# A change to a kernel

A Trainium2 kernel in raw Bass. Each change is traced through the code before it is run; then its result is given, and at the end why.

## The inputs

From the reference program:

~~~python
D_MODEL = 2048
BATCH = 1
SEQ = 256
DEPTH = 1
PLE_DIM = 256
EPS = 1e-6
GM_CHUNK = 128
GM_GROUP_DIM = 128
GM_GROUPS = D_MODEL // 256
GM_WIDTH = GM_GROUPS * GM_GROUP_DIM
DN_HEAD_DIM = 128
DN_HEADS = D_MODEL // DN_HEAD_DIM
DN_WIDTH = DN_HEADS * DN_HEAD_DIM
DN_CONV = 4
DN_CHUNK = 64
D_FF = ((-(-(8 * D_MODEL) // 3) + 255) // 256) * 256
IN_SIZES = (2 * GM_WIDTH, 3 * DN_WIDTH, DN_WIDTH, DN_HEADS, DN_HEADS, 2 * D_MODEL)
IN_WIDTH = sum(IN_SIZES)
IN_SPLIT_POINTS = tuple(int(c) for c in np.cumsum(IN_SIZES)[:-1])
kernel_name = "hybrid_gmlp_gated_deltanet_block"
~~~

The reference program's inputs, by name, type and shape:

~~~text
x: float32 [1, 256, 2048]
p: float32 [1, 1, 256, 256]
norm_mix: float32 [1, 2048]
w_in: float32 [1, 2048, 14368]
gm_v_norm: float32 [1, 1024]
gm_w_s: float32 [1, 8, 128, 128]
gm_b_s: float32 [1, 8, 128]
dn_conv_w: float32 [1, 4, 6144]
dn_a_log: float32 [1, 16]
dn_dt_bias: float32 [1, 16]
dn_out_norm: float32 [1, 128]
w_branch_a: float32 [1, 1024, 2048]
w_branch_b: float32 [1, 2048, 2048]
w_out: float32 [1, 2048, 2048]
norm_ffn: float32 [1, 2048]
w_gate_up: float32 [1, 2048, 11264]
w_down: float32 [1, 5632, 2048]
ple_norm: float32 [1, 2048]
w_ple_gate: float32 [1, 2048, 2048]
w_ple_proj: float32 [1, 256, 2048]
norm_final: float32 [2048]
~~~

## The kernel

This version passes the check below. Parts that the changes do not touch are left out, as marked.

~~~python
import numpy as np
import concourse.bass as bass
from concourse import mybir
F32 = mybir.dt.float32
F32R = mybir.dt.float32r
ACT = mybir.ActivationFunctionType
ALU = mybir.AluOpType
ds = bass.ds
P = 128
SEQ = 256
D = 2048
TILES = SEQ // P
KD = D // P
HEADS = 16
GROUP = 4
NGROUPS = HEADS // GROUP
GM = 1024
GMT = GM // P
FF = 5632
KF = FF // P
PLE = 256
COLS = 512
HALF_K = 2
RING = 4
LEAD = 3
EPS = 1e-6
BIG = 1e30
HID = D // P // HALF_K
HGM = GM // P // HALF_K
HFF = KF // HALF_K
NB = D // COLS
FB = FF // COLS
BLK_U, BLK_V, BLK_Q, BLK_K, BLK_DV, BLK_Z, BLK_GA, BLK_GB = 0, 2, 4, 8, 12, 16, 20, 24
C_MIX, C_FFN, C_PLE, C_FIN, C_GMV, C_DNO, C_CONV = 0, 16, 32, 48, 64, 72, 73
NCOL = C_CONV + 4 * 48
PLAN = [("qkv", 4, 3 * HID, (2, 1)), ("uv", 1, 4 * HID, (2, 2)), ("z", 2, 2 * HID, (1, 1)),
# ... lines 37 to 44 left out
TOTAL = _h
def half_of(phase, i, n):
    return H0[phase] + PER[phase] * i + n
def use_of(phase, i, buf, n):
    base, per = U0[phase]
    return base[buf] + per[buf] * i + n
def build(nc, win, wba, wa, wb, wo, wgu, wd, wpg, wpp, xT_d, pT_d, cols_d, hv_d, gmw_d, gmb_d, out_d):
    scratch_m = nc.dram_tensor("inv_in", (4, 8, 32, 32), F32, kind="Internal").ap()
    scratch_x = nc.dram_tensor("inv_out", (2, 4, 8, 32, 32), F32, kind="Internal").ap()
    cursor = [(nc.sbuf_base + 63) // 64 * 64]
    def at(name, shape, dt, offset=None):
        size = int(np.prod(shape[1:])) * 4
        if offset is None:
            offset = cursor[0]
            cursor[0] += (size + 31) // 32 * 32
        return nc.alloc_sbuf_tensor_at(name, shape, dt, offset=offset)
    def sem(name):
        return nc.alloc_semaphore(name)
# ... lines 63 to 70 left out
    def shared(name, shape, dt, kib):
        return at(name, shape, dt, offset=region + int(kib * 1024))
    oT = shared("oT", [P, HEADS, SEQ], F32, 0)
    conv = [shared(f"conv_{c}", [P, GROUP, SEQ], F32, 16 + 4 * n) for n, c in enumerate("qkv")]
    qn = shared("qn", [P, GROUP, SEQ], F32, 28)
    kn = shared("kn", [P, GROUP, SEQ], F32, 32)
    vbeta = shared("vbeta", [P, 8, P], F32, 36)
    kbeg = shared("kbeg", [P, GROUP, P], F32, 40)
    ktail = shared("ktail", [P, GROUP, P], F32, 42)
    qdec = shared("qdec", [P, GROUP, P], F32, 44)
    negm = shared("negm", [P, 8, P], F32, 46)
    qkT = shared("qkT", [P, 8, P], F32, 50)
    inv = shared("inv", [P, 8, P], F32, 54)
    invT = shared("invT", [P, 8, P], F32, 58)
    blk_m = shared("blk_m", [32, 32, 32], F32, 62)
    blk_x = shared("blk_x", [32, 32, 32], F32, 66)
    blk_t = shared("blk_t", [32, 32, 32], F32, 70)
    vnew = shared("vnew", [P, 8, P], F32, 74)
    p32 = shared("p32", [P, 8, 32], F32, 78)
    p64 = shared("p64", [64, 8, 64], F32, 79)
# ... lines 91 to 95 left out
    gmb = shared("gmb", [P, GMT, P], F32, 66)
    ytmp = shared("ytmp", [P, GMT, SEQ], F32, 16)
    wba_sb = shared("wba_sb", [P, KD, 48], F32, 62)
    g1 = shared("g1", [48, SEQ], F32, 66)
    g2 = shared("g2", [48, SEQ], F32, 67)
    praw = shared("praw", [P, PLE // P, SEQ], F32, 70)
    mask_m = shared("mask_m", [P, P], F32, 85)
    mask_q = shared("mask_q", [P, P], F32, 85.5)
    bg = shared("bg", [80, SEQ], F32, 86)
    ident = shared("ident", [P, P], F32, 87)
# ... lines 106 to 116 left out
    R = at("R", [P, SEQ], F32)
# ... lines 118 to 121 left out
    length = at("length", [P, 3, 8], F32)
# ... lines 123 to 131 left out
    acc = [nc.alloc_psum_tensor(f"acc{n}", [P, 2, COLS], F32) for n in range(2)]
    ps = [nc.alloc_psum_tensor(f"ps{n}", [P, 2, COLS], F32) for n in range(2)]
    psf = [x[:].rearrange("p a n -> p (a n)") for x in ps]
    def heads(flat, width):
        return flat.rearrange("p (h n) -> p h n", n=width)
    accv = [heads(a[:].rearrange("p a n -> p (a n)"), SEQ) for a in acc]
    psv = [heads(x, SEQ) for x in psf]
    psq = [heads(x, P) for x in psf]
# ... lines 140 to 143 left out
    pool_step, waits_carried = sem("pool_step"), sem("waits_carried")
    consts_made, wba_scaled = sem("consts_made"), sem("wba_scaled")
    sq_added, sq_summed, mean_inv, r_done = sem("sq_added"), sem("sq_summed"), sem("mean_inv"), sem("r_done")
    x0_gain, x0_sq, x0_hi, x0_lo = sem("x0_gain"), sem("x0_sq"), sem("x0_hi"), sem("x0_lo")
# ... lines 148 to 150 left out
    pre_done, conv_mac, conv_done, conv_silu = sem("pre_done"), sem("conv_mac"), sem("conv_done"), sem("conv_silu")
    convv_silu = sem("convv_silu")
    qk_sq, sel_done, g_out = sem("qk_sq"), sem("sel_done"), sem("g_out")
    qk_len, qk_mean, qk_inv, qk_root, qk_diag, qk_rows = (sem("qk_len"), sem("qk_mean"), sem("qk_inv"), sem("qk_root"),
                                                          sem("qk_diag"), sem("qk_rows"))
    qk_normed, diff_done, decay_done, qdec_done = sem("qk_normed"), sem("diff_done"), sem("decay_done"), sem("qdec_done")
    gram_m_out, gram_q_out, negm_done, qkT_done = sem("gram_m_out"), sem("gram_q_out"), sem("negm_done"), sem("qkT_done")
    kT_out, vT_out, k_scaled, v_scaled = sem("kT_out"), sem("vT_out"), sem("k_scaled"), sem("v_scaled")
    m_stored, m_in, x_inv, x_stored, invT_placed, inv_zero = (sem("m_stored"), sem("m_in"), sem("x_inv"), sem("x_stored"),
                                                           sem("invT_placed"), sem("inv_zero"))
    merge_out, merge_act, merge_dve = sem("merge_out"), sem("merge_act"), sem("merge_dve")
    delta_out, delta_act, delta_dve = sem("delta_out"), sem("delta_act"), sem("delta_dve")
    o_len, o_mean, o_root, o_diag, o_rows, ps_free = (sem("o_len"), sem("o_mean"), sem("o_root"), sem("o_diag"), sem("o_rows"),
                                                      sem("ps_free"))
    o_gained, inv_placed = sem("o_gained"), sem("inv_placed")
    gm_masked, v_gelu, v_mean, v_root, v_normed = sem("gm_masked"), sem("v_gelu"), sem("v_mean"), sem("v_root"), sem("v_normed")
    u_scaled, u_gelu, sv_out, sv_biased, ya_dve, ya_hi, ya_lo = (sem("u_scaled"), sem("u_gelu"), sem("sv_out"), sem("sv_biased"),
                                                               sem("ya_dve"), sem("ya_hi"), sem("ya_lo"))
# ... lines 169 to 195 left out
    def use_half(pe, phase, i, n, buf, first, last, kt0, xhi, xlo, rows=False):
# ... lines 197 to 220 left out
    def acc_full(eng, phase, i, end):
        eng.wait_ge(half_used, half_of(phase, i, end))
    def carry_wait(eng):
        eng.sem_inc(waits_carried, 1)
    def bc(ap, n):
        return ap.unsqueeze(2).to_broadcast([ap.shape[0], ap.shape[1], n])
    def over(r, n):
        return r.unsqueeze(1).to_broadcast([r.shape[0], n, r.shape[1]])
    def piece(ap, j):
        return ap[:, 2 * j:2 * j + 2]
    def tiles(ap, blk, j):
        return ap[:, ds(4 * blk + 2 * j, 2)]
    with nc.Block() as block:
# ... lines 234 to 241 left out
            def w_in_block(phase, i, blk, n0, skip=0):
                for n in range(skip, HID):
                    load_half(sp, win, (blk * HID + n) * P, half_of(phase, i, n0 + n), n0 + n)
# ... lines 245 to 288 left out
        def _(pool):
            g = nc.gpsimd
            def chain(ins, value):
                ins.then_inc(pool_step, 1)
                pool.wait_ge(pool_step, value)
# ... lines 294 to 303 left out
            g.memset(bg[:], 0.0).then_inc(consts_made, 1)
            g.memset(pre[:, :, 0:4], 0.0).then_inc(consts_made, 1)
            chain(g.memset(sqsum[:], 0.0), 4)
            for c in range(4):
                pool.wait_ge(x0_sq, c + 1)
                chain(g.tensor_tensor(sqsum[:], sqsum[:], piece(t[1], 0), ALU.add), 5 + c)
                g.tensor_tensor(sqsum[:], sqsum[:], piece(t[1], 1), ALU.add).then_inc(sq_added, 1)
                pool.wait_ge(sq_added, c + 1)
            pool.wait_ge(cols_in, 16)
            pool.wait_ge(ba_in, 32)
            g.tensor_tensor(wba_sb[:], wba_sb[:], bc(cols[:, C_MIX:C_MIX + KD], 48), ALU.mult).then_inc(wba_scaled, 1)
            INV_STEPS = 64
            def invert(d, v):
                pool.wait_ge(negm_done, d + 1)
                carry_wait(pool)
                chain(g.memset(blk_x[:], 0.0), v + 1)
                carry_wait(pool)
                chain(g.memset(blk_x[:].rearrange("p i j -> p (i j)")[:, 0:1024:33], 1.0), v + 2)
                pool.wait_ge(m_stored, 64 * (d + 1))
                carry_wait(pool)
                pool.dma_start(blk_m[:], scratch_m.rearrange("a h i j -> (a h) i j")).then_inc(m_in, 16)
                g.memset(inv[:], 0.0)
                g.memset(invT[:], 0.0).then_inc(inv_zero, 1)
                pool.wait_ge(m_in, 16 * (d + 1))
                for j in range(31):
                    r, c = 31 - j, j + 1
                    tmp = blk_t[:, 0:r, 0:c]
                    chain(g.tensor_tensor(tmp, blk_m[:, j + 1:32, j:j + 1].to_broadcast([32, r, c]),
                                          blk_x[:, j:j + 1, 0:c].to_broadcast([32, r, c]), ALU.mult), v + 3 + 2 * j)
                    chain(g.tensor_tensor(blk_x[:, j + 1:32, 0:c], blk_x[:, j + 1:32, 0:c], tmp, ALU.add), v + 4 + 2 * j)
                carry_wait(pool)
                g.tensor_copy(blk_t[:], blk_x[:].rearrange("p i j -> p j i")).then_inc(x_inv, 1)
                pool.wait_ge(x_inv, d + 1)
                carry_wait(pool)
                pool.dma_start(scratch_x[1].rearrange("a h i j -> (a h) i j"), blk_t[:]).then_inc(x_stored, 16)
                pool.dma_start(scratch_x[0].rearrange("a h i j -> (a h) i j"), blk_x[:]).then_inc(x_stored, 16)
                pool.wait_ge(x_stored, 32 * (d + 1))
                pool.wait_ge(inv_zero, d + 1)
                carry_wait(pool)
                for a in range(4):
                    pool.dma_start(invT[32 * a:32 * a + 32, :, 32 * a:32 * a + 32],
                                   scratch_x[1, a].rearrange("h i j -> i h j")).then_inc(invT_placed, 16)
            v0 = 8
            with pool.Fori(0, NGROUPS) as d:
                invert(d, v0 + d * INV_STEPS)
            v0 += NGROUPS * INV_STEPS
            pool.wait_ge(invT_placed, 64 * NGROUPS)
            pool.dma_start(gmw[:], gmw_d).then_inc(gm_in, 16)
            pool.dma_start(gmb[:].rearrange("p g n -> p (g n)"), gmb_d.to_broadcast([P, GM])).then_inc(gm_in, 16)
            pool.dma_start(praw[:], pT_d).then_inc(p_in, 16)
            pool.wait_ge(gm_in, 32)
            g.affine_select(out=gmw[:], in_=gmw[:], compare_op=ALU.is_ge, fill=0.0, base=0,
                            pattern=[[0, GMT], [1, P]], channel_multiplier=-1).then_inc(gm_masked, 1)
# ... lines 357 to 397 left out
        def _(pe):
# ... lines 399 to 425 left out
            def first_sum():
                pe.wait_ge(sq_added, 4)
                sum_squares(0)
            pe.wait_ge(consts_made, 6)
            def x_part(c):
                return lambda: pe.wait_ge(x0_lo, c + 1)
            x_part(0)()
            def tok_tile(ap, h, m):
                return ap[:, h, m * P:(m + 1) * P]
            def columns(src, n, signal):
                for h in range(GROUP):
                    for m in range(TILES):
                        c = 8 * n + 2 * h + m
                        last = mm(psf[0][:, c:c + 1], tok_tile(src, h, m), ones[:, 0:1], start=True, stop=True)
                last.then_inc(signal, 1)
            def rows(src, signal):
                for b in range(2):
                    last = mm(ps[0][:, b], ones[:], piece(src, b).rearrange("p h n -> p (h n)"), start=True, stop=True)
                last.then_inc(signal, 1)
# ... lines 445 to 447 left out
                    pe.wait_ge(ps_free, 1)
                columns(t[1], 1, qk_len)
            def k_rows(g):
                pe.wait_ge(qk_diag, 2 * g + 1)
                rows(t[1], qk_rows)
            def q_columns(g):
                pe.wait_ge(qk_sq, 2 * g + 2)
                pe.wait_ge(negm_done, g + 1)
                columns(t[0], 0, qk_len)
            def q_rows(g):
                pe.wait_ge(qk_diag, 2 * g + 2)
                rows(t[0], qk_rows)
            def grams(g):
                pe.wait_ge(ps_free, g + 1)
                pe.wait_ge(sel_done, g + 1)
                for h in range(GROUP):
                    last = mm(psv[1][:, h], selg[32:48, h:h + 1].to_broadcast([16, P]), bg[32:48, :], start=True, stop=True)
                last.then_inc(g_out, 1)
                pe.wait_ge(qk_normed, 2 * g + 1)
                for m in range(TILES):
                    for h in range(GROUP):
                        last = mm(psq[0][:, 4 * m + h], tok_tile(kn, h, m), tok_tile(kn, h, m), start=True, stop=True)
                last.then_inc(gram_m_out, 1)
            def transpose_k(g):
                pe.wait_ge(diff_done, 2 * g + 2)
                for m in range(TILES):
                    for h in range(GROUP):
                        last = nc.tensor.transpose(psq[1][:, 4 * m + h], tok_tile(kn, h, m), ident[:])
                last.then_inc(kT_out, 1)
            def gram_q(g):
                pe.wait_ge(qk_normed, 2 * g + 2)
                pe.wait_ge(k_scaled, 2 * g + 2)
                for m in range(TILES):
                    for h in range(GROUP):
                        last = mm(psq[1][:, 4 * m + h], tok_tile(kn, h, m), tok_tile(qn, h, m), start=True, stop=True)
                last.then_inc(gram_q_out, 1)
            def transpose_v(d):
                pe.wait_ge(convv_silu, d + 1)
                pe.wait_ge(qkT_done, d + 1)
                for m in range(TILES):
                    for h in range(GROUP):
                        last = nc.tensor.transpose(psq[1][:, 4 * m + h], tok_tile(conv[2], h, m), ident[:])
                last.then_inc(vT_out, 1)
            PAIRS = ((0, 32), (64, 96))
            def merge32_a(d):
                pe.wait_ge(invT_placed, 64 * (d + 1))
                pe.wait_ge(qk_normed, 2 * d + 2)
                carry_wait(pe)
                for a, (top, low) in enumerate(PAIRS):
                    for x in range(8):
                        last = mm(ps[0][top:top + 32, a, 32 * x:32 * x + 32], negm[low:low + 32, x, top:top + 32],
                                  invT[low:low + 32, x, low:low + 32], start=True, stop=True)
                last.then_inc(merge_out, 1)
            def merge32_b(d):
                pe.wait_ge(merge_act, 3 * d + 2)
                pe.wait_ge(v_scaled, 2 * d + 2)
                pe.wait_ge(inv_placed, 64 * (d + 1))
                carry_wait(pe)
                for a, (top, low) in enumerate(PAIRS):
                    for x in range(8):
                        last = mm(ps[1][top:top + 32, a, 32 * x:32 * x + 32], inv[top:top + 32, x, top:top + 32],
                                  p32[top:top + 32, x], start=True, stop=True)
                for x in range(8):
                    last = mm(ps[1][32:64, 0, 256 + 32 * x:288 + 32 * x], p32[0:32, x], inv[0:32, x, 0:32], start=True, stop=True)
                last.then_inc(merge_out, 1)
            def merge64_a(d):
                pe.wait_ge(merge_dve, 4 * d + 2)
                pe.wait_ge(merge_act, 3 * d + 3)
                carry_wait(pe)
                for x in range(8):
                    last = mm(ps[0][0:64, 0, 64 * x:64 * x + 64], negm[64:128, x, 0:64], invT[64:128, x, 64:128], start=True, stop=True)
                last.then_inc(merge_out, 1)
            def merge64_b(d):
                pe.wait_ge(merge_dve, 4 * d + 3)
                carry_wait(pe)
                for x in range(8):
                    last = mm(ps[0][0:64, 1, 64 * x:64 * x + 64], inv[0:64, x, 0:64], p64[:, x], start=True, stop=True)
# ... lines 525 to 552 left out
            def o_columns(d, g=None):
                pe.wait_ge(delta_act, 3 * d + 3)
                if g is not None:
                    pe.wait_ge(qk_mean, 2 * g + 1)
                columns(t[2], 2, o_len)
            def k_rows_after_o(g):
                pe.wait_ge(o_mean, 2 * g - 1)
                k_rows(g)
            def o_row(d, g=None):
                pe.wait_ge(o_diag, d + 1)
                if g is not None:
                    pe.wait_ge(qk_normed, 2 * g + 1)
                rows(t[2], o_rows)
            FINISH = {3: transpose_v, 4: merge32_a, 5: merge32_b, 6: merge64_a, 7: merge64_b, 8: first_tile, 9: carry,
                      10: second_tile, 11: outputs}
            START = {15: grams, 18: transpose_k, 19: q_columns, 21: q_rows, 22: gram_q}
            def stages(d, g, n0):
                steps = {}
                def put(n, f, *a):
                    if n0 <= n < n0 + HID:
                        steps.setdefault(n - n0, []).append(lambda: f(*a))
                if d is not None:
                    for n, f in FINISH.items():
                        put(n, f, d)
                    put(12, o_columns, d, g)
                    put(14, o_row, d, g)
                if g is not None:
                    put(11, k_columns, g, d is None)
                    put(13, k_rows if d is None else k_rows_after_o, g)
                    for n, f in START.items():
                        put(n, f, g)
                return steps
# ... lines 585 to 617 left out
            def operand_ready(done, last):
                return lambda: pe.wait_ge(done, last)
# ... lines 620 to 626 left out
                def f():
                    pe.wait_ge(res[n]["added"], 9)
                    sum_squares(n + 1)
# ... lines 630 to 652 left out
        def _(act):
            f = nc.scalar.activation
            def split(phase, i, a, b):
                for n in range(a, b):
                    split_hi(act, phase, i, n)
            def root(n):
                act.wait_ge(mean_inv, 2 * n + 2)
                f(R[:], Rt[:], ACT.Sqrt).then_inc(r_done, 1)
# ... lines 661 to 674 left out
            def silu_qk(c, p, g):
                act.wait_ge(conv_done, 12 * g + 4 * (p + 1))
                f(conv[c][:], conv[c][:], ACT.Silu).then_inc(conv_silu, 1)
                act.wait_ge(conv_silu, 2 * g + p + 1)
                f(t[c][:], conv[c][:], ACT.Square).then_inc(qk_sq, 1)
            def silu_k(g):
                silu_qk(1, 0, g)
            def silu_q(g):
                silu_qk(0, 1, g)
            def k_root(d):
                act.wait_ge(qk_inv, 2 * d + 1)
                f(length[:, 1], length[:, 1], ACT.Sqrt).then_inc(qk_root, 1)
            def q_root(d):
                act.wait_ge(qk_inv, 2 * d + 2)
                f(length[:, 0], length[:, 0], ACT.Sqrt).then_inc(qk_root, 1)
            def g_exp(d):
                act.wait_ge(g_out, d + 1)
                f(vnew[:, 4:8], psv[1][:, :, P:SEQ], ACT.Exp).then_inc(decay_done, 1)
            def decay_m(d):
                act.wait_ge(diff_done, 2 * d + 1)
                f(negm[:], negm[:], ACT.Exp, scale=-1.0).then_inc(decay_done, 1)
            def decay_q(d):
                act.wait_ge(diff_done, 2 * d + 2)
                f(qkT[:], qkT[:], ACT.Exp).then_inc(decay_done, 1)
            def silu_v(d):
                act.wait_ge(conv_done, 12 * d + 12)
                f(conv[2][:], conv[2][:], ACT.Silu).then_inc(convv_silu, 1)
            def copy_p32(d):
                act.wait_ge(merge_out, 4 * d + 1)
                for a, top in enumerate((0, 64)):
                    f(p32[top:top + 32], heads(ps[0][top:top + 32, a, 0:256], 32), ACT.Copy).then_inc(merge_act, 1)
            def copy_inv(d):
                act.wait_ge(merge_out, 4 * d + 2)
                f(inv[32:64, :, 0:32], heads(ps[1][32:64, 0, 256:512], 32), ACT.Copy).then_inc(merge_act, 1)
            def copy_v0(d):
                act.wait_ge(delta_out, 5 * d + 1)
                f(vnew[:, 0:4], psq[1][:, 0:4], ACT.Copy).then_inc(delta_act, 1)
            def copy_v1(d):
                act.wait_ge(delta_out, 5 * d + 4)
                f(vnew[:, 4:8], psq[0][:, 4:8], ACT.Copy).then_inc(delta_act, 1)
            def square_o(d):
                act.wait_ge(delta_out, 5 * d + 5)
                f(t[2][:], psv[1], ACT.Square).then_inc(delta_act, 1)
            def o_rt(d):
                act.wait_ge(o_mean, 2 * d + 2)
                f(length[:, 2], length[:, 2], ACT.Sqrt).then_inc(o_root, 1)
            def store_m(g):
                act.wait_ge(negm_done, g + 1)
                carry_wait(act)
                for a in range(4):
                    act.dma_start(scratch_m[a].rearrange("h i j -> i h j"),
                                  negm[32 * a:32 * a + 32, :, 32 * a:32 * a + 32]).then_inc(m_stored, 16)
            def place_inv(d):
                act.wait_ge(x_stored, 32 * (d + 1))
                act.wait_ge(inv_zero, d + 1)
                carry_wait(act)
                for a in range(4):
                    act.dma_start(inv[32 * a:32 * a + 32, :, 32 * a:32 * a + 32],
                                  scratch_x[0, a].rearrange("h i j -> i h j")).then_inc(inv_placed, 16)
            FINISH = {2: (silu_v,), 4: (place_inv,), 5: (copy_p32,), 6: (copy_inv,), 9: (copy_v0,), 11: (copy_v1,),
                      12: (square_o,), 13: (o_rt,)}
            START = {10: (silu_k,), 12: (k_root,), 16: (g_exp, decay_m), 17: (decay_q, store_m), 18: (silu_q,), 20: (q_root,)}
            def beta_g():
                act.wait_ge(ba_dve, 1)
                f(bg[0:16, :], g1[0:16, :], ACT.Sigmoid).then_inc(ba_act, 1)
                f(hv[32:48, 2:3], hv[32:48, 1:2], ACT.Exp).then_inc(ba_act, 1)
                act.wait_ge(ba_dve, 3)
                f(g2[32:48, :], g2[32:48, :], ACT.Exp, scale=-1.0).then_inc(ba_act, 1)
                act.wait_ge(ba_act, 3)
                f(g2[32:48, :], g2[32:48, :], ACT.Ln, bias=1.0).then_inc(ba_act, 1)
            def tails():
                act.wait_ge(ba_dve, 7)
                f(bg[64:80, 0:P], bg[32:48, 0:P], ACT.Exp, bias=bg[32:48, P - 1:P], scale=-1.0).then_inc(ba_act, 1)
            def tok_exp():
                act.wait_ge(tok_done, 2)
                f(tok[:, 3], tok[:, 1], ACT.Exp).then_inc(tok_eg, 1)
# ... lines 751 to 769 left out
            def v_block(b):
                acc_full(act, "uv", 0, HID * (b + 1))
                if b == 0:
                    act.wait_ge(qk_normed, 2 * NGROUPS)
                for m in range(TILES):
                    x = f(vg[:, m, COLS * b:COLS * (b + 1)], acc[b][:, m], ACT.Gelu, scale=rcol[:, m:m + 1])
                    x.then_inc(v_gelu, 1)
                    if m == TILES - 1:
                        act.wait_ge(v_gelu, 4 * b + 3)
                        act.sem_inc(acc_read[b], 1)
                    else:
                        act.wait_ge(v_gelu, 4 * b + 2 * m + 1)
                    f(t[2][:, 0:2].rearrange("p a n -> p (a n)"), vg[:, m, COLS * b:COLS * (b + 1)], ACT.Square,
                      accum_out=vsum[:, b, m:m + 1]).then_inc(v_gelu, 1)
                    act.wait_ge(v_gelu, 4 * b + 2 * m + 2)
# ... lines 785 to 865 left out
        def _(dve):
            v = nc.vector
            def split(phase, i, a, b):
                for n in range(a, b):
                    split_lo(dve, phase, i, n)
# ... lines 871 to 901 left out
            def convolve(c, p, g, pair):
                for tap in range(4):
                    for n in range(2):
                        h = 2 * pair + n
                        y = conv[c][:, h]
                        w = cols[:, ds(C_CONV + tap * 48 + c * HEADS + GROUP * g + h, 1)]
                        src = pre[:, h, 1 + tap:1 + tap + SEQ]
                        if tap == 0:
                            ins = v.tensor_scalar(y, src, w, None, ALU.mult)
                        else:
                            dve.wait_ge(conv_mac, 36 * g + 12 * p + 6 * pair + 2 * (tap - 1) + n + 1)
                            ins = v.scalar_tensor_tensor(y, src, w, y, ALU.mult, ALU.add)
                        ins.then_inc(conv_done if tap == 3 else conv_mac, 1)
            def conv_a(c, p):
                return lambda g: convolve(c, p, g, 0)
            def conv_b(c, p):
                return lambda g: convolve(c, p, g, 1)
            def invert_mean(n, c, eps, factor, d):
                dve.wait_ge(qk_len, 2 * d + n)
                x = length[:, c]
                v.tensor_scalar(x, psf[0][:, 8 * c:8 * c + 8], eps, factor, ALU.add, ALU.mult).then_inc(qk_mean, 1)
                dve.wait_ge(qk_mean, 2 * d + n)
                v.reciprocal(x, x).then_inc(qk_inv, 1)
            def k_mean(d):
                invert_mean(1, 1, EPS, 1.0, d)
            def q_mean(d):
                invert_mean(2, 0, EPS, float(P), d)
            def diagonal(c, signal):
                v.tensor_tensor(t[c][:].rearrange("p h (m n) -> p (h m) n", n=P), over(ident[:], 8), bc(length[:, c], P),
                                ALU.mult).then_inc(signal, 1)
            def k_diag(d):
                dve.wait_ge(qk_root, 2 * d + 1)
                diagonal(1, qk_diag)
            def q_diag(d):
                dve.wait_ge(qk_root, 2 * d + 2)
                diagonal(0, qk_diag)
            def norm_k(d):
                dve.wait_ge(qk_rows, 2 * d + 1)
                v.tensor_tensor(kn[:], psv[0], conv[1][:], ALU.mult).then_inc(qk_normed, 1)
            def norm_q(d):
                dve.wait_ge(qk_rows, 2 * d + 2)
                v.tensor_tensor(qn[:], psv[0], conv[0][:], ALU.mult).then_inc(qk_normed, 1)
                dve.wait_ge(qk_normed, 2 * d + 2)
                v.tensor_tensor(qdec[:], qn[:, :, P:SEQ], vnew[:, 4:8, :], ALU.mult).then_inc(qdec_done, 1)
            def token(k, m, h, d):
                return tok[:, k, m, ds(GROUP * d + h, 1)]
            def tokens(k, m, d):
                return bc(tok[:, k, m, ds(GROUP * d, GROUP)], P)
            def diff_m(d):
                dve.wait_ge(decay_done, 3 * d + 1)
                for m in range(TILES):
                    for h in range(GROUP):
# ... lines 954 to 992 left out
            def copy_nwT(d):
                dve.wait_ge(delta_out, 5 * d + 2)
                v.tensor_scalar(nwT[:], psq[1][:, 4:8], -1.0, None, ALU.mult).then_inc(delta_dve, 1)
            def copy_state(d):
                dve.wait_ge(delta_out, 5 * d + 3)
                v.tensor_copy(state[:], psq[0][:, 0:4]).then_inc(delta_dve, 1)
            def o_inv(d):
                dve.wait_ge(o_len, d + 1)
                v.tensor_scalar(length[:, 2], psf[0][:, 16:24], 1.0 / P, EPS, ALU.mult, ALU.add).then_inc(o_mean, 1)
                dve.wait_ge(o_mean, 2 * d + 1)
                v.reciprocal(length[:, 2], length[:, 2]).then_inc(o_mean, 1)
                dve.wait_ge(delta_act, 3 * d + 3)
                v.tensor_scalar(oT[:, ds(GROUP * d, GROUP)], psv[1], cols[:, C_DNO:C_DNO + 1], None, ALU.mult).then_inc(o_gained, 1)
            def o_diagonal(d):
                dve.wait_ge(o_root, d + 1)
                diagonal(2, o_diag)
            def norm_o(d):
                dve.wait_ge(o_gained, d + 1)
                dve.wait_ge(o_rows, d + 1)
                o = oT[:, ds(GROUP * d, GROUP)]
                v.tensor_tensor(o, o, psv[0], ALU.mult).then_inc(ps_free, 1)
            def select_heads(g):
                v.tensor_copy(selg[32:48, :], ident[32:48, ds(32 + GROUP * g, GROUP)]).then_inc(sel_done, 1)
            FINISH = {0: (make_qkT, conv_a(2, 2)), 1: (conv_b(2, 2),), 4: (scale_v,), 6: (copy_invT32,), 7: (copy_p64,),
                      8: (copy_invT64,), 9: (copy_nwT,), 10: (copy_state,), 13: (o_inv,), 14: (o_diagonal,), 15: (norm_o,)}
            START = {8: (conv_a(1, 0),), 9: (conv_b(1, 0),), 11: (select_heads,), 12: (k_mean,), 13: (k_diag,), 14: (norm_k,),
                     16: (diff_m, conv_a(0, 1)), 17: (make_negm, diff_q, conv_b(0, 1)), 19: (scale_k,), 20: (q_mean,),
                     21: (q_diag,), 22: (norm_q,)}
            def beta_g():
                dve.wait_ge(ba_out, 1)
                v.tensor_tensor(g1[:], psf[1][0:48, 0:SEQ], R[0:48, :], ALU.mult).then_inc(ba_dve, 1)
                dve.wait_ge(ba_dve, 1)
                v.tensor_scalar(g1[32:48, :], g1[32:48, :], hv[32:48, 0:1], None, ALU.add).then_inc(ba_dve, 1)
                dve.wait_ge(ba_dve, 2)
                v.scalar_tensor_tensor(g2[32:48, :], g1[32:48, :], -1.0, g1[32:48, :], ALU.mult, ALU.max).then_inc(ba_dve, 1)
                dve.wait_ge(rcol_out, 1)
                v.tensor_copy(rcol[:], psf[0][:, COLS:COLS + TILES]).then_inc(rcol_done, 1)
                dve.wait_ge(ba_act, 4)
                v.scalar_tensor_tensor(g1[32:48, :], g1[32:48, :], 0.0, g2[32:48, :], ALU.max, ALU.add).then_inc(ba_dve, 1)
                dve.wait_ge(ba_dve, 4)
                v.tensor_scalar(g2[32:48, :], g1[32:48, :], hv[32:48, 2:3], -1.0, ALU.mult, ALU.mult).then_inc(ba_dve, 1)
                dve.wait_ge(ba_dve, 5)
                for m in range(TILES):
                    v.tensor_tensor_scan(bg[32:48, m * P:(m + 1) * P], ones[32:48, :], g2[32:48, m * P:(m + 1) * P], 0.0,
                                         ALU.mult, ALU.add).then_inc(ba_dve, 1)
# ... lines 1038 to 1205 left out
def features(a, n):
    return np.ascontiguousarray(a.reshape(SEQ, n, P).transpose(2, 1, 0))
def kernel(**inputs):
# ... lines 1209 to 1216 left out
    def per_feature(x):
        return x.reshape(-1, P).T
# ... lines 1219 to 1235 left out
    args = [nc.dram_tensor(f"in_{k}", x.shape, mybir.dt.from_np(x.dtype), kind="ExternalInput").ap() for k, x in arrays.items()]
    out = nc.dram_tensor("out_T", (P, KD, SEQ), F32, kind="ExternalOutput").ap()
# ... lines 1238 to 1242 left out
~~~

## The check

Each version is built for the chip and then run in the instruction-level simulator with its race detector on. The run must end, and the outputs must be finite and agree with the reference within bounds. A version can fail by a data race, a semaphore race, a deadlock, NaN or inf, wrong values, a read of memory that it has not written, or a refusal by the build. The simulator fills memory that was never written with NaN and refuses most reads of bytes that still belong to an earlier tile.

## Change 1, to the kernel above

~~~diff
--- before.py
+++ after.py
@@ -49,8 +49,8 @@
     base, per = U0[phase]
     return base[buf] + per[buf] * i + n
 def build(nc, win, wba, wa, wb, wo, wgu, wd, wpg, wpp, xT_d, pT_d, cols_d, hv_d, gmw_d, gmb_d, out_d):
-    scratch_m = nc.dram_tensor("inv_in", (4, 8, 32, 32), F32, kind="Internal").ap()
-    scratch_x = nc.dram_tensor("inv_out", (2, 4, 8, 32, 32), F32, kind="Internal").ap()
+    scratch_m = nc.dram_tensor("inv_in", (8, 4, 32, 32), F32, kind="Internal").ap()
+    scratch_x = nc.dram_tensor("inv_out", (8, 4, 8, 4, 32), F32, kind="Internal").ap()
     cursor = [(nc.sbuf_base + 63) // 64 * 64]
     def at(name, shape, dt, offset=None):
         size = int(np.prod(shape[1:])) * 4
@@ -72,7 +72,6 @@
         return at(name, shape, dt, offset=region + int(kib * 1024))
     oT = shared("oT", [P, HEADS, SEQ], F32, 0)
     conv = [shared(f"conv_{c}", [P, GROUP, SEQ], F32, 16 + 4 * n) for n, c in enumerate("qkv")]
-    qn = shared("qn", [P, GROUP, SEQ], F32, 28)
     kn = shared("kn", [P, GROUP, SEQ], F32, 32)
     vbeta = shared("vbeta", [P, 8, P], F32, 36)
     kbeg = shared("kbeg", [P, GROUP, P], F32, 40)
@@ -82,9 +81,12 @@
     qkT = shared("qkT", [P, 8, P], F32, 50)
     inv = shared("inv", [P, 8, P], F32, 54)
     invT = shared("invT", [P, 8, P], F32, 58)
-    blk_m = shared("blk_m", [32, 32, 32], F32, 62)
-    blk_x = shared("blk_x", [32, 32, 32], F32, 66)
-    blk_t = shared("blk_t", [32, 32, 32], F32, 70)
+    blk_m = shared("blk_m", [P, 32, 32], F32, 62)
+    blk_x = shared("blk_x", [P, 32, 8], F32, 66)
+    blk_eye = shared("blk_eye", [P, 32, 8], F32, 67)
+    blk_t = shared("blk_t", [P, 32, 8], F32, 68)
+    blk_xT = shared("blk_xT", [P, 8, 32], F32, 69)
+    diagT = shared("diagT", [P, 8, 32], F32, 70)
     vnew = shared("vnew", [P, 8, P], F32, 74)
     p32 = shared("p32", [P, 8, 32], F32, 78)
     p64 = shared("p64", [64, 8, 64], F32, 79)
@@ -96,8 +98,8 @@
     gmb = shared("gmb", [P, GMT, P], F32, 66)
     ytmp = shared("ytmp", [P, GMT, SEQ], F32, 16)
     wba_sb = shared("wba_sb", [P, KD, 48], F32, 62)
-    g1 = shared("g1", [48, SEQ], F32, 66)
-    g2 = shared("g2", [48, SEQ], F32, 67)
+    g1 = shared("g1", [48, SEQ], F32, 71)
+    g2 = shared("g2", [48, SEQ], F32, 72)
     praw = shared("praw", [P, PLE // P, SEQ], F32, 70)
     mask_m = shared("mask_m", [P, P], F32, 85)
     mask_q = shared("mask_q", [P, P], F32, 85.5)
@@ -151,9 +153,9 @@
     pre_done, conv_mac, conv_done, conv_silu = sem("pre_done"), sem("conv_mac"), sem("conv_done"), sem("conv_silu")
     convv_silu = sem("convv_silu")
     qk_sq, sel_done, g_out = sem("qk_sq"), sem("sel_done"), sem("g_out")
-    qk_len, qk_mean, qk_inv, qk_root, qk_diag, qk_rows = (sem("qk_len"), sem("qk_mean"), sem("qk_inv"), sem("qk_root"),
-                                                          sem("qk_diag"), sem("qk_rows"))
-    qk_normed, diff_done, decay_done, qdec_done = sem("qk_normed"), sem("diff_done"), sem("decay_done"), sem("qdec_done")
+    qk_len, qk_mean, k_inv, k_rooted, k_diag_done, k_rows_out = (sem("qk_len"), sem("qk_mean"), sem("k_inv"), sem("k_rooted"),
+                                                                 sem("k_diag_done"), sem("k_rows_out"))
+    k_normed, diff_done, decay_done, qdec_done = sem("k_normed"), sem("diff_done"), sem("decay_done"), sem("qdec_done")
     gram_m_out, gram_q_out, negm_done, qkT_done = sem("gram_m_out"), sem("gram_q_out"), sem("negm_done"), sem("qkT_done")
     kT_out, vT_out, k_scaled, v_scaled = sem("kT_out"), sem("vT_out"), sem("k_scaled"), sem("v_scaled")
     m_stored, m_in, x_inv, x_stored, invT_placed, inv_zero = (sem("m_stored"), sem("m_in"), sem("x_inv"), sem("x_stored"),
@@ -162,7 +164,7 @@
     delta_out, delta_act, delta_dve = sem("delta_out"), sem("delta_act"), sem("delta_dve")
     o_len, o_mean, o_root, o_diag, o_rows, ps_free = (sem("o_len"), sem("o_mean"), sem("o_root"), sem("o_diag"), sem("o_rows"),
                                                       sem("ps_free"))
-    o_gained, inv_placed = sem("o_gained"), sem("inv_placed")
+    o_gained, diagT_in, eye_made = sem("o_gained"), sem("diagT_in"), sem("eye_made")
     gm_masked, v_gelu, v_mean, v_root, v_normed = sem("gm_masked"), sem("v_gelu"), sem("v_mean"), sem("v_root"), sem("v_normed")
     u_scaled, u_gelu, sv_out, sv_biased, ya_dve, ya_hi, ya_lo = (sem("u_scaled"), sem("u_gelu"), sem("sv_out"), sem("sv_biased"),
                                                                sem("ya_dve"), sem("ya_hi"), sem("ya_lo"))
@@ -304,6 +306,13 @@
             g.memset(bg[:], 0.0).then_inc(consts_made, 1)
             g.memset(pre[:, :, 0:4], 0.0).then_inc(consts_made, 1)
             chain(g.memset(sqsum[:], 0.0), 4)
+            g.memset(inv[:], 0.0)
+            g.memset(invT[:], 0.0).then_inc(inv_zero, 1)
+            g.memset(blk_eye[:], 0.0).then_inc(eye_made, 1)
+            pool.wait_ge(eye_made, 1)
+            for q in range(4):
+                g.memset(blk_eye[32 * q:32 * q + 32].rearrange("p i c -> p (i c)")[:, 8 * q:256:33], 1.0).then_inc(eye_made, 1)
+                pool.wait_ge(eye_made, q + 2)
             for c in range(4):
                 pool.wait_ge(x0_sq, c + 1)
                 chain(g.tensor_tensor(sqsum[:], sqsum[:], piece(t[1], 0), ALU.add), 5 + c)
@@ -312,44 +321,42 @@
             pool.wait_ge(cols_in, 16)
             pool.wait_ge(ba_in, 32)
             g.tensor_tensor(wba_sb[:], wba_sb[:], bc(cols[:, C_MIX:C_MIX + KD], 48), ALU.mult).then_inc(wba_scaled, 1)
-            INV_STEPS = 64
+            INV_STEPS = 63
             def invert(d, v):
-                pool.wait_ge(negm_done, d + 1)
-                carry_wait(pool)
-                chain(g.memset(blk_x[:], 0.0), v + 1)
-                carry_wait(pool)
-                chain(g.memset(blk_x[:].rearrange("p i j -> p (i j)")[:, 0:1024:33], 1.0), v + 2)
                 pool.wait_ge(m_stored, 64 * (d + 1))
                 carry_wait(pool)
-                pool.dma_start(blk_m[:], scratch_m.rearrange("a h i j -> (a h) i j")).then_inc(m_in, 16)
-                g.memset(inv[:], 0.0)
-                g.memset(invT[:], 0.0).then_inc(inv_zero, 1)
+                pool.dma_start(blk_m[:].rearrange("p i j -> p (i j)"),
+                               scratch_m.rearrange("x a i j -> (x a) (i j)").unsqueeze(0).to_broadcast([4, 32, 1024])).then_inc(m_in, 16)
+                chain(g.tensor_copy(blk_x[:], blk_eye[:]), v + 1)
                 pool.wait_ge(m_in, 16 * (d + 1))
                 for j in range(31):
-                    r, c = 31 - j, j + 1
+                    r, c = 31 - j, j // 4 + 1
                     tmp = blk_t[:, 0:r, 0:c]
-                    chain(g.tensor_tensor(tmp, blk_m[:, j + 1:32, j:j + 1].to_broadcast([32, r, c]),
-                                          blk_x[:, j:j + 1, 0:c].to_broadcast([32, r, c]), ALU.mult), v + 3 + 2 * j)
-                    chain(g.tensor_tensor(blk_x[:, j + 1:32, 0:c], blk_x[:, j + 1:32, 0:c], tmp, ALU.add), v + 4 + 2 * j)
+                    chain(g.tensor_tensor(tmp, blk_m[:, j + 1:32, j:j + 1].to_broadcast([P, r, c]),
+                                          blk_x[:, j:j + 1, 0:c].to_broadcast([P, r, c]), ALU.mult), v + 2 + 2 * j)
+                    chain(g.tensor_tensor(blk_x[:, j + 1:32, 0:c], blk_x[:, j + 1:32, 0:c], tmp, ALU.add), v + 3 + 2 * j)
                 carry_wait(pool)
-                g.tensor_copy(blk_t[:], blk_x[:].rearrange("p i j -> p j i")).then_inc(x_inv, 1)
+                g.tensor_copy(blk_xT[:], blk_x[:].rearrange("p i c -> p c i")).then_inc(x_inv, 1)
                 pool.wait_ge(x_inv, d + 1)
                 carry_wait(pool)
-                pool.dma_start(scratch_x[1].rearrange("a h i j -> (a h) i j"), blk_t[:]).then_inc(x_stored, 16)
-                pool.dma_start(scratch_x[0].rearrange("a h i j -> (a h) i j"), blk_x[:]).then_inc(x_stored, 16)
-                pool.wait_ge(x_stored, 32 * (d + 1))
-                pool.wait_ge(inv_zero, d + 1)
+                pool.dma_start(scratch_x.rearrange("x a c q i -> q (x a) c i"), blk_xT[:]).then_inc(x_stored, 16)
+                pool.wait_ge(x_stored, 16 * (d + 1))
+                carry_wait(pool)
+                pool.dma_start(diagT[:], scratch_x.rearrange("x a c q i -> (a c q) x i")).then_inc(diagT_in, 16)
+                pool.wait_ge(diagT_in, 16 * (d + 1))
                 carry_wait(pool)
                 for a in range(4):
-                    pool.dma_start(invT[32 * a:32 * a + 32, :, 32 * a:32 * a + 32],
-                                   scratch_x[1, a].rearrange("h i j -> i h j")).then_inc(invT_placed, 16)
+                    g.tensor_copy(invT[32 * a:32 * a + 32, :, 32 * a:32 * a + 32], diagT[32 * a:32 * a + 32]).then_inc(invT_placed, 1)
+                    pool.wait_ge(invT_placed, 4 * d + a + 1)
+                    carry_wait(pool)
             v0 = 8
             with pool.Fori(0, NGROUPS) as d:
                 invert(d, v0 + d * INV_STEPS)
             v0 += NGROUPS * INV_STEPS
-            pool.wait_ge(invT_placed, 64 * NGROUPS)
+            pool.wait_ge(x_stored, 16 * NGROUPS)
             pool.dma_start(gmw[:], gmw_d).then_inc(gm_in, 16)
             pool.dma_start(gmb[:].rearrange("p g n -> p (g n)"), gmb_d.to_broadcast([P, GM])).then_inc(gm_in, 16)
+            pool.wait_ge(merge_out, 4 * NGROUPS - 3)
             pool.dma_start(praw[:], pT_d).then_inc(p_in, 16)
             pool.wait_ge(gm_in, 32)
             g.affine_select(out=gmw[:], in_=gmw[:], compare_op=ALU.is_ge, fill=0.0, base=0,
@@ -448,22 +455,19 @@
                     pe.wait_ge(ps_free, 1)
                 columns(t[1], 1, qk_len)
             def k_rows(g):
-                pe.wait_ge(qk_diag, 2 * g + 1)
-                rows(t[1], qk_rows)
+                pe.wait_ge(k_diag_done, g + 1)
+                rows(t[1], k_rows_out)
             def q_columns(g):
                 pe.wait_ge(qk_sq, 2 * g + 2)
                 pe.wait_ge(negm_done, g + 1)
                 columns(t[0], 0, qk_len)
-            def q_rows(g):
-                pe.wait_ge(qk_diag, 2 * g + 2)
-                rows(t[0], qk_rows)
             def grams(g):
                 pe.wait_ge(ps_free, g + 1)
                 pe.wait_ge(sel_done, g + 1)
                 for h in range(GROUP):
                     last = mm(psv[1][:, h], selg[32:48, h:h + 1].to_broadcast([16, P]), bg[32:48, :], start=True, stop=True)
                 last.then_inc(g_out, 1)
-                pe.wait_ge(qk_normed, 2 * g + 1)
+                pe.wait_ge(k_normed, g + 1)
                 for m in range(TILES):
                     for h in range(GROUP):
                         last = mm(psq[0][:, 4 * m + h], tok_tile(kn, h, m), tok_tile(kn, h, m), start=True, stop=True)
@@ -475,11 +479,10 @@
                         last = nc.tensor.transpose(psq[1][:, 4 * m + h], tok_tile(kn, h, m), ident[:])
                 last.then_inc(kT_out, 1)
             def gram_q(g):
-                pe.wait_ge(qk_normed, 2 * g + 2)
                 pe.wait_ge(k_scaled, 2 * g + 2)
                 for m in range(TILES):
                     for h in range(GROUP):
-                        last = mm(psq[1][:, 4 * m + h], tok_tile(kn, h, m), tok_tile(qn, h, m), start=True, stop=True)
+                        last = mm(psq[1][:, 4 * m + h], tok_tile(kn, h, m), tok_tile(conv[0], h, m), start=True, stop=True)
                 last.then_inc(gram_q_out, 1)
             def transpose_v(d):
                 pe.wait_ge(convv_silu, d + 1)
@@ -490,18 +493,21 @@
                 last.then_inc(vT_out, 1)
             PAIRS = ((0, 32), (64, 96))
             def merge32_a(d):
-                pe.wait_ge(invT_placed, 64 * (d + 1))
-                pe.wait_ge(qk_normed, 2 * d + 2)
+                pe.wait_ge(diagT_in, 16 * (d + 1))
+                pe.wait_ge(qk_mean, 2 * d + 2)
                 carry_wait(pe)
                 for a, (top, low) in enumerate(PAIRS):
                     for x in range(8):
                         last = mm(ps[0][top:top + 32, a, 32 * x:32 * x + 32], negm[low:low + 32, x, top:top + 32],
-                                  invT[low:low + 32, x, low:low + 32], start=True, stop=True)
+                                  diagT[low:low + 32, x], start=True, stop=True)
+                for a, bank in ((0, 1), (1, 1), (2, 0)):
+                    part = slice(32 * a, 32 * a + 32)
+                    for x in range(8):
+                        last = mm(ps[0][part, bank, 256 + 32 * x:288 + 32 * x], diagT[part, x], ident[part, part], start=True, stop=True)
                 last.then_inc(merge_out, 1)
             def merge32_b(d):
-                pe.wait_ge(merge_act, 3 * d + 2)
+                pe.wait_ge(merge_act, 6 * d + 5)
                 pe.wait_ge(v_scaled, 2 * d + 2)
-                pe.wait_ge(inv_placed, 64 * (d + 1))
                 carry_wait(pe)
                 for a, (top, low) in enumerate(PAIRS):
                     for x in range(8):
@@ -511,8 +517,9 @@
                     last = mm(ps[1][32:64, 0, 256 + 32 * x:288 + 32 * x], p32[0:32, x], inv[0:32, x, 0:32], start=True, stop=True)
                 last.then_inc(merge_out, 1)
             def merge64_a(d):
+                pe.wait_ge(invT_placed, 4 * d + 4)
                 pe.wait_ge(merge_dve, 4 * d + 2)
-                pe.wait_ge(merge_act, 3 * d + 3)
+                pe.wait_ge(merge_act, 6 * d + 6)
                 carry_wait(pe)
                 for x in range(8):
                     last = mm(ps[0][0:64, 0, 64 * x:64 * x + 64], negm[64:128, x, 0:64], invT[64:128, x, 64:128], start=True, stop=True)
@@ -561,11 +568,11 @@
             def o_row(d, g=None):
                 pe.wait_ge(o_diag, d + 1)
                 if g is not None:
-                    pe.wait_ge(qk_normed, 2 * g + 1)
+                    pe.wait_ge(k_normed, g + 1)
                 rows(t[2], o_rows)
             FINISH = {3: transpose_v, 4: merge32_a, 5: merge32_b, 6: merge64_a, 7: merge64_b, 8: first_tile, 9: carry,
                       10: second_tile, 11: outputs}
-            START = {15: grams, 18: transpose_k, 19: q_columns, 21: q_rows, 22: gram_q}
+            START = {15: grams, 18: transpose_k, 19: q_columns, 21: gram_q}
             def stages(d, g, n0):
                 steps = {}
                 def put(n, f, *a):
@@ -682,11 +689,8 @@
             def silu_q(g):
                 silu_qk(0, 1, g)
             def k_root(d):
-                act.wait_ge(qk_inv, 2 * d + 1)
-                f(length[:, 1], length[:, 1], ACT.Sqrt).then_inc(qk_root, 1)
-            def q_root(d):
-                act.wait_ge(qk_inv, 2 * d + 2)
-                f(length[:, 0], length[:, 0], ACT.Sqrt).then_inc(qk_root, 1)
+                act.wait_ge(k_inv, d + 1)
+                f(length[:, 1], length[:, 1], ACT.Sqrt).then_inc(k_rooted, 1)
             def g_exp(d):
                 act.wait_ge(g_out, d + 1)
                 f(vnew[:, 4:8], psv[1][:, :, P:SEQ], ACT.Exp).then_inc(decay_done, 1)
@@ -703,6 +707,9 @@
                 act.wait_ge(merge_out, 4 * d + 1)
                 for a, top in enumerate((0, 64)):
                     f(p32[top:top + 32], heads(ps[0][top:top + 32, a, 0:256], 32), ACT.Copy).then_inc(merge_act, 1)
+                for a, bank in ((0, 1), (1, 1), (2, 0)):
+                    part = slice(32 * a, 32 * a + 32)
+                    f(inv[part, :, part], heads(ps[0][part, bank, 256:512], 32), ACT.Copy).then_inc(merge_act, 1)
             def copy_inv(d):
                 act.wait_ge(merge_out, 4 * d + 2)
                 f(inv[32:64, :, 0:32], heads(ps[1][32:64, 0, 256:512], 32), ACT.Copy).then_inc(merge_act, 1)
@@ -722,18 +729,11 @@
                 act.wait_ge(negm_done, g + 1)
                 carry_wait(act)
                 for a in range(4):
-                    act.dma_start(scratch_m[a].rearrange("h i j -> i h j"),
+                    act.dma_start(scratch_m[:, a].rearrange("x i j -> i x j"),
                                   negm[32 * a:32 * a + 32, :, 32 * a:32 * a + 32]).then_inc(m_stored, 16)
-            def place_inv(d):
-                act.wait_ge(x_stored, 32 * (d + 1))
-                act.wait_ge(inv_zero, d + 1)
-                carry_wait(act)
-                for a in range(4):
-                    act.dma_start(inv[32 * a:32 * a + 32, :, 32 * a:32 * a + 32],
-                                  scratch_x[0, a].rearrange("h i j -> i h j")).then_inc(inv_placed, 16)
-            FINISH = {2: (silu_v,), 4: (place_inv,), 5: (copy_p32,), 6: (copy_inv,), 9: (copy_v0,), 11: (copy_v1,),
+            FINISH = {2: (silu_v,), 5: (copy_p32,), 6: (copy_inv,), 9: (copy_v0,), 11: (copy_v1,),
                       12: (square_o,), 13: (o_rt,)}
-            START = {10: (silu_k,), 12: (k_root,), 16: (g_exp, decay_m), 17: (decay_q, store_m), 18: (silu_q,), 20: (q_root,)}
+            START = {10: (silu_k,), 12: (k_root,), 16: (g_exp, decay_m), 17: (decay_q, store_m), 18: (silu_q,)}
             def beta_g():
                 act.wait_ge(ba_dve, 1)
                 f(bg[0:16, :], g1[0:16, :], ACT.Sigmoid).then_inc(ba_act, 1)
@@ -770,7 +770,8 @@
             def v_block(b):
                 acc_full(act, "uv", 0, HID * (b + 1))
                 if b == 0:
-                    act.wait_ge(qk_normed, 2 * NGROUPS)
+                    act.wait_ge(qdec_done, NGROUPS)
+                    act.wait_ge(gram_q_out, NGROUPS)
                 for m in range(TILES):
                     x = f(vg[:, m, COLS * b:COLS * (b + 1)], acc[b][:, m], ACT.Gelu, scale=rcol[:, m:m + 1])
                     x.then_inc(v_gelu, 1)
@@ -916,33 +917,27 @@
                 return lambda g: convolve(c, p, g, 0)
             def conv_b(c, p):
                 return lambda g: convolve(c, p, g, 1)
-            def invert_mean(n, c, eps, factor, d):
-                dve.wait_ge(qk_len, 2 * d + n)
-                x = length[:, c]
-                v.tensor_scalar(x, psf[0][:, 8 * c:8 * c + 8], eps, factor, ALU.add, ALU.mult).then_inc(qk_mean, 1)
-                dve.wait_ge(qk_mean, 2 * d + n)
-                v.reciprocal(x, x).then_inc(qk_inv, 1)
-            def k_mean(d):
-                invert_mean(1, 1, EPS, 1.0, d)
-            def q_mean(d):
-                invert_mean(2, 0, EPS, float(P), d)
+            def k_mean(g):
+                dve.wait_ge(qk_len, 2 * g + 1)
+                x = length[:, 1]
+                v.tensor_scalar(x, psf[0][:, 8:16], EPS, None, ALU.add).then_inc(qk_mean, 1)
+                dve.wait_ge(qk_mean, 2 * g + 1)
+                v.reciprocal(x, x).then_inc(k_inv, 1)
+            def q_mean(g):
+                dve.wait_ge(qk_len, 2 * g + 2)
+                v.tensor_scalar(length[:, 0], psf[0][:, 0:8], EPS, P * EPS, ALU.add, ALU.mult).then_inc(qk_mean, 1)
             def diagonal(c, signal):
                 v.tensor_tensor(t[c][:].rearrange("p h (m n) -> p (h m) n", n=P), over(ident[:], 8), bc(length[:, c], P),
                                 ALU.mult).then_inc(signal, 1)
-            def k_diag(d):
-                dve.wait_ge(qk_root, 2 * d + 1)
-                diagonal(1, qk_diag)
-            def q_diag(d):
-                dve.wait_ge(qk_root, 2 * d + 2)
-                diagonal(0, qk_diag)
-            def norm_k(d):
-                dve.wait_ge(qk_rows, 2 * d + 1)
-                v.tensor_tensor(kn[:], psv[0], conv[1][:], ALU.mult).then_inc(qk_normed, 1)
-            def norm_q(d):
-                dve.wait_ge(qk_rows, 2 * d + 2)
-                v.tensor_tensor(qn[:], psv[0], conv[0][:], ALU.mult).then_inc(qk_normed, 1)
-                dve.wait_ge(qk_normed, 2 * d + 2)
-                v.tensor_tensor(qdec[:], qn[:, :, P:SEQ], vnew[:, 4:8, :], ALU.mult).then_inc(qdec_done, 1)
+            def k_diag(g):
+                dve.wait_ge(k_rooted, g + 1)
+                diagonal(1, k_diag_done)
+            def norm_k(g):
+                dve.wait_ge(k_rows_out, g + 1)
+                v.tensor_tensor(kn[:], psv[0], conv[1][:], ALU.mult).then_inc(k_normed, 1)
+            def decay_q(g):
+                dve.wait_ge(conv_silu, 2 * g + 2)
+                v.tensor_tensor(qdec[:], conv[0][:, :, P:SEQ], vnew[:, 4:8, :], ALU.mult).then_inc(qdec_done, 1)
             def token(k, m, h, d):
                 return tok[:, k, m, ds(GROUP * d + h, 1)]
             def tokens(k, m, d):
@@ -998,7 +993,7 @@
                 v.tensor_copy(state[:], psq[0][:, 0:4]).then_inc(delta_dve, 1)
             def o_inv(d):
                 dve.wait_ge(o_len, d + 1)
-                v.tensor_scalar(length[:, 2], psf[0][:, 16:24], 1.0 / P, EPS, ALU.mult, ALU.add).then_inc(o_mean, 1)
+                v.scalar_tensor_tensor(length[:, 2], psf[0][:, 16:24], 1.0 / P, length[:, 0], ALU.mult, ALU.add).then_inc(o_mean, 1)
                 dve.wait_ge(o_mean, 2 * d + 1)
                 v.reciprocal(length[:, 2], length[:, 2]).then_inc(o_mean, 1)
                 dve.wait_ge(delta_act, 3 * d + 3)
@@ -1016,8 +1011,7 @@
             FINISH = {0: (make_qkT, conv_a(2, 2)), 1: (conv_b(2, 2),), 4: (scale_v,), 6: (copy_invT32,), 7: (copy_p64,),
                       8: (copy_invT64,), 9: (copy_nwT,), 10: (copy_state,), 13: (o_inv,), 14: (o_diagonal,), 15: (norm_o,)}
             START = {8: (conv_a(1, 0),), 9: (conv_b(1, 0),), 11: (select_heads,), 12: (k_mean,), 13: (k_diag,), 14: (norm_k,),
-                     16: (diff_m, conv_a(0, 1)), 17: (make_negm, diff_q, conv_b(0, 1)), 19: (scale_k,), 20: (q_mean,),
-                     21: (q_diag,), 22: (norm_q,)}
+                     16: (diff_m, conv_a(0, 1)), 17: (make_negm, diff_q, conv_b(0, 1)), 19: (scale_k, decay_q), 20: (q_mean,)}
             def beta_g():
                 dve.wait_ge(ba_out, 1)
                 v.tensor_tensor(g1[:], psf[1][0:48, 0:SEQ], R[0:48, :], ALU.mult).then_inc(ba_dve, 1)
~~~

### Trace

1. Hunks in order.
 - `scratch_m` becomes (8,4,32,32) and `scratch_x` becomes (8,4,8,4,32).
 - `qn` is dropped. `blk_m` grows to 128 partitions. `blk_x`, `blk_eye`, `blk_t`, `blk_xT`, `diagT` sit at 66 to 71 KiB; `g1`, `g2` move to 71 and 72.
 - Semaphores: `qk_inv/root/diag/rows/normed` become `k_*`; `inv_placed` goes; `diagT_in` and `eye_made` come.
 - Pool: early zeroing of `inv`, `invT`; building `blk_eye`; new `invert`; later waits before the `gmw`, `gmb`, `praw` loads.
 - PE: `q_rows` goes; `gram_q`, `merge32_a`, `merge32_b`, `merge64_a` change.
 - ACT: `q_root` and `place_inv` go; `copy_p32` gains three copies; `store_m` and `v_block` change.
 - DVE: `norm_q` becomes `decay_q`; `q_mean` and `o_inv` change.

2. Layout in KiB: `blk_m` 62–66, `blk_x` 66–67, `blk_eye` 67–68, `blk_t` 68–69, `blk_xT` 69–70, `diagT` 70–71, `g1` 71–72, `g2` 72–73, `vnew` from 74. `wba_sb` takes 62–65, so the early `blk_eye` misses it. `gmb` covers 66–70 and `praw` 70–72. Lines 91 to 95 are left out, so other tenants are unknown.

3. Identity. For quadrant q, local column c stands for j = 4c+q, so the flat index is 8(4c+q)+c = 33c+8q. The slice `8 * q:256:33` gives, at q=0, 0..231 (8 elements) and, at q=3, 24..255 (8 elements). `eye_made` is waited at 1, then 2 to 5. Correct.

4. Inverse recurrence. `blk_m` partition 32q+4x+a receives block (x,a) in all four quadrants. At j=0: r=31, c=1. At j=15: r=16, c=4. At j=30: r=1, c=8. Columns with 4c+q > j are still zero in row j, so extra lanes add zero and no needed column is skipped. Chain values: v+1 for the copy, v+2 and v+3 at j=0, v+62 and v+63 at j=30. `INV_STEPS = 63` matches; the base 8 equals the last 5+c at c=3.

5. Scratch round trip. The store maps partition 32q+(4x+a) through `q (x a) c i`: strides q 32, (x a) 1024, c 128, i 1. Reading as `(a c q) x i` merges 1024/128/32 into one partition stride of 32, so `diagT[32a+4c+q, x, i]` is X[i, 4c+q], the transposed block. The DRAM side has 4 dimensions, and shapes [4,32,8,32] against [128,8,32] differ in form but not in count (32768); likewise [4,32,1024] against [128,1024]. Whether the builder accepts this regrouping is not printed; the order agrees. The SBUF side keeps partitions in dim 0, as the Trainium skill's SBUF page demands.

6. Does anything overwrite scratch or `diagT` early? Pool waits `m_in`, `x_stored` and `diagT_in` in sequence. The next group's `m_stored` needs `negm_done`, hence `grams`, hence `ps_free` from `norm_o` of the previous group, behind that group's merges. Closed.

7. Zeroing once: are stale blocks read in trip 1? `inv` receives diagonal blocks 0, 1, 2 and `[32:64, :, 0:32]` in every trip; the read `inv[0:64, x, 0:64]` otherwise touches only `[0:32, 32:64]`, which is never rewritten and stays zero. Block 3 of `inv` is not read. For `invT`, the printed writes are diagonals; `copy_invT32` and `copy_invT64` are left out, their destinations taken on no guess beyond their counts. `inv_zero` now has no waiter. The zeroing precedes awaited Pool memsets, then the `diagT` DMA, `diagT_in`, PE and `merge_out`, so ACT's writes follow it; the GPSIMD queue is strict FIFO by the Trainium skill's PSUM page, and each core owns the same partitions in both instructions.

8. PSUM in `merge32_a`. Main products: quadrant 0 bank 0, quadrant 2 bank 1, columns 0–255. Identity products: a=0 quadrant 0 bank 1, a=1 quadrant 1 bank 1, a=2 quadrant 2 bank 0, columns 256–511. Could different row tiles collide? All five bank × quadrant pairs differ, and the Trainium skill's PSUM page measures the row-tile collision within one bank × quadrant. `start=True` clears nobody else's data. The output is diagT.T @ I = X, same start partition for both operands. Reads of earlier `ps[0]` end with `q_mean`, and `qk_mean >= 2d+2` is waited.

9. Counts. `copy_p32` gives 2+3 and `copy_inv` 1: six per trip. Waits are 5 and 6 at d=0, 17 and 18 at d=2, 23 and 24 at d=3. `invT_placed` reaches 4d+4, awaited in `merge64_a`. `copy_p32` for d+1 writes `inv` after `merge_out` 4d+5, behind PE's `merge64_b(d)`.

10. Pool's `invT` diagonal copies may run beside DVE's `copy_invT32`. Diagonal bytes are disjoint from off-diagonal ones, if that left-out helper writes only those, so byte overlap is not shown.

11. Q path. Scaling q by s = 1/sqrt(P(S+EPS)) before an RMS norm equals replacing EPS by EPS/s² = P·EPS·(S+EPS); `q_mean` stores exactly (S+EPS)·(P·EPS). Column 2h+m matches in both `length[:, 0]` and `psf[0][:, 16:24]`. `o_inv` has one PSUM input and one SBUF input, which is legal. `length[:, 0]` of d is read at step 13 of the following span, before `q_mean(d+1)` at step 20; `o_len` carries the `qk_mean` ordering back through PE, so the same-engine read is safe.

12. `decay_q` waits `conv_silu` 2g+2 (ACT step 18); `vnew[:, 4:8]` is covered by `diff_m`'s `decay_done` 3d+1. `copy_v1` overwrites that half only after `delta_out`, behind `merge32_a`, behind `q_mean`, which follows `decay_q` on DVE. `gram_q` reads `conv[0]` after PE's `qk_sq` wait in `q_columns`. The next rewrite of `conv[0]` at step 16 comes after `make_qkT`, left out, whose input is `gram_q`'s output.

13. Tail. `gmb` follows `x_stored` 64, when `blk_xT` has been read. `praw` covers `diagT`; Pool's copies are awaited and `merge_out >= 13` is exactly `merge32_a(3)`. Is there a cycle? That merge needs `diagT_in`, `qk_mean` and earlier PE work, none of it from the delayed loads as printed. `v_block` waits 4 on both last users of `conv[0]`; the position of `vg` is not printed.

14. No printed line fails. The riskiest new access is PE's direct read of `diagT` with later overwrite by `praw`; `pool.wait_ge(merge_out, 4 * NGROUPS - 3)` closes it. Residual risk lies in the regrouped DMA shapes and the left-out helpers. Forecast: it passes.

Verdict before the run: it passes the check (chance of passing: 73 in 100).

### Result

The version passed the check.

## Why change 1 passed

A near version failed with a data race:

~~~text
RaceCondition: Serialization hazard (Pool instruction with Q7 core 0 writing SBUF partitions 32-47 then Pool instruction with Q7 core 2 writing SBUF partitions 32-47): the earlier instruction is Pool instruction #20 and engine Pool is only synchronized with Pool instructions through #18 when the current instruction issues; two Q7 cores both reading, or both writing, the same 16 SBUF partitions at the same time can corrupt data and hang the Pool engine (seen on trn2 hardware). Make the Pool engine wait for the earlier instruction's completion before it issues the current one.
Earlier instruction:
[cut]
~~~

From that version to this one:

~~~diff
--- before.py
+++ after.py
@@ -101,5 +101,5 @@
     g1 = shared("g1", [48, SEQ], F32, 71)
     g2 = shared("g2", [48, SEQ], F32, 72)
-    praw = shared("praw", [P, PLE // P, SEQ], F32, 71)
+    praw = shared("praw", [P, PLE // P, SEQ], F32, 70)
     mask_m = shared("mask_m", [P, P], F32, 85)
     mask_q = shared("mask_q", [P, P], F32, 85.5)
@@ -313,4 +313,5 @@
             for q in range(4):
                 g.memset(blk_eye[32 * q:32 * q + 32].rearrange("p i c -> p (i c)")[:, 8 * q:256:33], 1.0).then_inc(eye_made, 1)
+                pool.wait_ge(eye_made, q + 2)
             for c in range(4):
                 pool.wait_ge(x0_sq, c + 1)
@@ -347,6 +348,7 @@
                 for a in range(4):
                     g.tensor_copy(invT[32 * a:32 * a + 32, :, 32 * a:32 * a + 32], diagT[32 * a:32 * a + 32]).then_inc(invT_placed, 1)
+                    pool.wait_ge(invT_placed, 4 * d + a + 1)
+                    carry_wait(pool)
             v0 = 8
-            pool.wait_ge(eye_made, 5)
             with pool.Fori(0, NGROUPS) as d:
                 invert(d, v0 + d * INV_STEPS)
@@ -355,4 +357,5 @@
             pool.dma_start(gmw[:], gmw_d).then_inc(gm_in, 16)
             pool.dma_start(gmb[:].rearrange("p g n -> p (g n)"), gmb_d.to_broadcast([P, GM])).then_inc(gm_in, 16)
+            pool.wait_ge(merge_out, 4 * NGROUPS - 3)
             pool.dma_start(praw[:], pT_d).then_inc(p_in, 16)
             pool.wait_ge(gm_in, 32)
~~~

The weakest place is the run of Pool instructions whose operands start at different partitions. `blk_eye[32 * q:32 * q + 32]` starts at 32q, so in the q=1 memset core 0 writes partitions 32-47. In a later instruction starting at 0, core 2 serves those partitions. The rule comes from the message: two Q7 cores must not both read or both write the same 16 partitions unordered, whichever tensor they touch. The GPSIMD page agrees that consecutive Pool instructions are no barrier between cores.

The near version waited only for `eye_made` 1 before the four memsets. Its `pool.wait_ge(eye_made, 5)` stood just before the `Fori`, after the `sqsum` additions. The message has core 0 then core 2 on 32-47, with Pool synchronized through #18 and #20 outstanding. The pair is likely the q=1 memset and the first `sqsum` addition, since the text of both instructions is cut; #18 and #20 fit the awaited `blk_eye` memset and the second memset after it.

Here `pool.wait_ge(eye_made, q + 2)` closes each memset: 2, 3, 4, 5. `pool.wait_ge(invT_placed, 4 * d + a + 1)` does the same for the `invT` copies, whose operands also start at 32a, before the next trip's `blk_x` copy from partition 0. Restoring only one of the two sets of waits is not run.

On a chip. No chip run of this version is shown, and a pass in the simulator leaves that open.

The trace in hindsight. The forecast was right. Step 3 recorded the deciding waits, `eye_made` 2 to 5, but as part of the identity's construction; step 13 noted that the `invT` copies are awaited. No step named the core hazard, and step 14 put the greatest risk on `diagT` and `praw`.

Step 7 is false in "each core owns the same partitions in both instructions" for the awaited memsets at q=1 to 3: at q=1 core 0 serves 32-47, where the zeroing from partition 0 uses core 2. It holds for the full `blk_eye` memset and for the q=0 memset, which also start at partition 0.

The pass settles step 5's doubt about the regrouped DMA shapes for the builder and simulator. Steps 2, 7, 10 and 12 leaned on left-out lines. The other counts recompute.

To carry over. When a change adds Pool compute instructions on partition slices, count the Q7 cores from each operand's start and check that a completion wait or an explicit drain precedes any later Pool instruction in which another core also reads, or also writes, the same 16 partitions, even for a different tensor.
